# A change to a kernel

A Trainium2 kernel in raw Bass. Each change is traced through the code before it is run; then its result is given, and at the end why.

## The inputs

From the reference program:

~~~python
D_MODEL = 1024
BATCH = 1
SEQ = 256
DEPTH = 1
CTX_LEN = 256
GRID_W = 64
POOL_WINDOWS = (2, 4, 8, 16)
POOL_GROUPS = len(POOL_WINDOWS)
POOL_GROUP_DIM = 128
POOL_WIDTH = POOL_GROUPS * POOL_GROUP_DIM
GLA_HEADS = 4
GLA_DK = D_MODEL // 2
GLA_DV = D_MODEL
GLA_HK = GLA_DK // GLA_HEADS
GLA_HV = GLA_DV // GLA_HEADS
GLA_GATE_RANK = 16
GLA_GATE_NORMALIZER = 16.0
GLA_CHUNK = 64
N_BRANCHES = 2
IN_WIDTHS = (POOL_WIDTH, GLA_DK, GLA_DK, GLA_DV, GLA_DV, N_BRANCHES * D_MODEL, 2 * GLA_GATE_RANK)
IN_SPLITS = tuple(int(s) for s in np.cumsum(IN_WIDTHS)[:-1])
D_IN = int(sum(IN_WIDTHS))
N_GROUPS = 4
EXPERTS_PER_GROUP = 8
N_EXPERTS = N_GROUPS * EXPERTS_PER_GROUP
TOP_K_IN_GROUP = 2
D_EXPERT = D_MODEL // 2
MOD_CHUNKS = 6
EPS = 1e-6
DEPTH_2 = 2
HEAD_DIM = 64
N_MIXERS = 2
MOBA_HEADS = 16
MOBA_BLOCK = 256
MOBA_TOPK = 3
MOBA_Q_CHUNK = 32
DIL_GROUPS = ((128, 1), (512, 4), (2048, 16))
DIL_HEADS_PER_GROUP = 4
DIL_HEADS = DIL_HEADS_PER_GROUP * len(DIL_GROUPS)
def setup_inputs(seed=0):
    out = dict(first_inputs(seed))
    for name, value in second_inputs(seed + 1).items():
        if name != "x":
            out[name + "_2"] = value
    return out
def setup_inputs(seed=0):
    import zlib
    import numpy as np
    out = dict(_drawn_inputs(seed))
    spreads = {}
    factors = {'c_ctx': 3.33,
     'norm1_g': 3.456,
     'gla_a2_f': 3.613,
     'gla_a2_b': 3.747,
     'gla_onorm_g': 6.762,
     'pool_scale': 3.187,
     'router_grp_b': 64.0,
     'router_exp_b': 64.0,
     'norm2_g': 8.0}
    for name, (base, spread) in spreads.items():
        noise = np.random.default_rng([zlib.crc32(name.encode()), seed]).standard_normal(out[name].shape)
        drawn = base * np.exp(spread * noise) if base else spread * noise
        out[name] = jnp.asarray(drawn.astype(out[name].dtype))
    for name, factor in factors.items():
        out[name] = (out[name] * factor).astype(out[name].dtype)
    return out
~~~

## The kernel

This version passes the check below. Parts that the changes do not touch are left out, as marked.

~~~python
import numpy as np
import concourse.bass as bass
from concourse import mybir
from contextlib import ExitStack
P = 128
D = 1024
KT = D // P
T = 256
TT = T // P
CH = 64
NCH = T // CH
NH = 4
HV = 256
DK = NH * P
RANK = 16
POOLG = 4
WINDOWS = (2, 4, 8, 16)
NE, NG, EG = 32, 4, 8
DE = 512
FF = 4096
SLAB = 4096
# ... lines 22 to 28 left out
SLOTS = 32
CAP = SLOTS
SC_W = 384
def constants():
# ... lines 33 to 35 left out
    parts = {
# ... lines 37 to 41 left out
        "suf": (s > t) * inv, "pre": (s < t) * inv, "all": np.full((P, P), inv),
    }
    for g, w in enumerate(WINDOWS):
# ... lines 45 to 47 left out
        parts[f"pool{g}"] = inside / (hi - lo) - (s == t)
    freq = (1.0 / (10000.0 ** (np.arange(0, HD, 2, dtype=np.float32) / HD))).astype(np.float32)
    ang = np.arange(T, dtype=np.float32)[:, None] * freq[None, :]
# ... lines 51 to 57 stand in the diff
    at, cols, n = {}, [], 0
    for name, a in parts.items():
        a = np.asarray(a, np.float32)
        at[name] = (n, a.shape[1])
# ... lines 62 to 73 left out
CONST_AT, _ = constants()
# ... lines 75 to 85 left out
    kind, g = PRODUCTS[l][i]
    return (f"qkv{l}",) + divmod("qkv".index(kind) * GROUPS[l] + g, 2)
EXPERTS_PER_TURN = 4
# ... lines 89 to 96 stand in the diff
              ("w_in", 1): 3, ("w_in", 4): 0, ("mod", 5): 2, ("mod", 6): 3, ("mod", 7): 2, ("w_in", 0): 1, ("mod", 8): 3,
              ("mod", 9): 2, ("w_in", 5): 0, ("mod", 10): 3, ("mod", 11): 2, ("w_in", 6): 3, ("w_in", 7): 2, ("w_in", 8): 1,
              ("w_in", 9): 0, ("w_in", 10): 3, ("pool_br", 0): 2, ("gla_br", 0): 1, ("gla_br", 1): 0, ("w_o", 0): 3, ("w_o", 1): 2}
def slab_plan():
# ... lines 101 to 105 left out
    order += [("moe", s) for s in range(3 * NE)]
# ... lines 107 to 113 left out
def bank_plan():
# ... lines 115 to 142 left out
    for tt in range(TT):
        order += [("hT", 2 * tt, "A"), ("hT", 2 * tt + 1, "A"), ("router", tt, "A")]
    order += [("logits", 0, "V")]
    order += [("rank", 0, "V"), ("count", 0, "V")]
    order += [("moe", (turn, kind, j), o) for turn in range(TURNS) for kind, j, o in TURN]
    order += [("xT", (0, i), "V") for i in range(4)]
    for l in range(2):
        order += [("xT", (2 * l + 1, i), "V") for i in range(4)]
        order += [(f"ff{l}", i, "A") for i in range(FF // 256)]
        if l == 0:
            order += [("xT", (2, i), "V") for i in range(4)]
    return order
SLAB_AT = slab_plan()
_ORDER = bank_plan()
# ... lines 157 to 163 stand in the diff
    if _name == "moe":
        _slot = AHEAD_SLOTS[_s] if _s < AHEAD else MOE_SLOTS[(_s - AHEAD) % len(MOE_SLOTS)]
    elif _n < SLAB_AT["moe", 0]:
        _slot = MIXER_SLOT[_name, _s]
    else:
        _slot = RING - 1 - (_n - SLAB_AT["qkv0", 0]) % RING
# ... lines 170 to 198 left out
BANK_AT = {(name, i): n for n, (name, i, _) in enumerate(_ORDER)}
OWNER = [o for _, _, o in _ORDER]
def build(nc, a, out):
# ... lines 202 to 208 left out
    with ctx:
        def sem(name):
            return ctx.enter_context(nc.semaphore(name))
        def sb(name, shape):
            return ctx.enter_context(nc.sbuf_tensor(name, shape, F32))
        NC = sum(w for _, w in CONST_AT.values())
        const = sb("const", [P, NC])
        def C(name):
            o, w = CONST_AT[name]
            return const[:, o:o + w]
        ident, ones = C("ident"), C("ones")
# ... lines 220 to 236 stand in the diff
        sq = at(20 * K1, KT, T)
        squares = [at(o * K1, D) for o in (20, 21, 24, 25)]
        cT = at(22 * K1, KT, T)
# ... lines 240 to 247 left out
        xtok = at(28 * K1, TT, D)
        ctok = at(30 * K1, TT, D)
# ... lines 250 to 261 left out
        bc_g1, bc_sh2, bc_n2 = (at(o * K1, D) for o in (16, 17, 26))
        bc_gain2, bc_g2 = (at(ARENA - o * K1, D) for o in (1, 2))
        xres = at(22 * K1, TT, D)
        lgT = at(44 * K1 + 512, T)
        eq, key, one, two, next_ = (at(44 * K1 + 768 + TT * NE * i, TT, NG, EG) for i in range(5))
        m1, m2, km, geq, gkey, grp, gdiff, gexp, drop, w1_, w2_ = (at(45 * K1 + 128 + TT * NG * i, TT, NG) for i in range(11))
        gm, gkm, gsum = (at(45 * K1 + 256 + TT * i, TT) for i in range(3))
        tmp = at(28 * K1, TT, D)
        h2tok = at(30 * K1, TT, D)
        ttok = at(20 * K1, TT, D)
        o_ = 28 * K1
        pick = at(o_, TT, EXPERTS_PER_TURN * SLOTS)
# ... lines 274 to 284 stand in the diff
        dcol = at(44 * K1, TT, P)
        dcomb = at(44 * K1 + 256, T)
        def split_at(name, o, *dims):
            t = nc.alloc_sbuf_tensor_at(name, [P, int(np.prod(dims))], F32R, offset=arena_at + 4 * o)
            names = " ".join(f"x{i}" for i in range(len(dims)))
            return t[:, :].rearrange(f"p ({names}) -> p {names}", **{f"x{i}": d for i, d in enumerate(dims)})
        xhi = split_at("xhi", 18 * K1, KT, T)
        xlo = split_at("xlo", 16 * K1, KT, T)
        whi = split_at("whi", 24 * K1, WB, SLAB // 2)
        wlo = split_at("wlo", 28 * K1, WB, SLAB // 2)
        w3hi = split_at("w3hi", 36 * K1, SLAB // 2)
        w3lo = split_at("w3lo", 34 * K1, SLAB // 2)
        hres = at(20 * K1, TT, D)
        rsum_ = at(22 * K1, TT, D)
        fin_g = at(ARENA - K1, D)
        ln_mix = at(38 * K1, 2, D)
        ln_mlp = at(40 * K1, 2, D)
# ... lines 302 to 361 left out
        OPENED = 2
        ring = ctx.enter_context(nc.psum_tensor("ring", [P, RB, 512], F32))
        acc = ctx.enter_context(nc.psum_tensor("acc", [P, TT, D], F32))
        consts_in = sem("consts_in")
        lr_in = sem("gate_rank_weights_in")
        pool_in = sem("pool_weights_in")
        router_in = sem("router_weights_in")
        ident_in = sem("identity_in")
        rows_in = sem("rows_in")
        tokens_in = {"x": sem("x_in"), "ctx": sem("ctx_in")}
        masks_in = sem("masks_in")
        landed = [sem(f"slab_landed{i}") for i in range(AHEAD)]
        used = sem("slab_used")
        bank_full = sem("bank_full")
        freed = {"V": sem("bank_freed_by_vector"), "A": sem("bank_freed_by_scalar")}
        bc_in = sem("broadcast_rows_in")
        bc2_in = sem("later_broadcast_rows_in")
        fin_in = sem("final_gain_in")
        x_again = sem("x_in_again")
        ln_in = [sem("mix_norm_rows_in"), sem("mlp_norm_rows_in")]
# ... lines 382 to 388 stand in the diff
        d_full = sem("dense_bank_full")
        d_act = sem("dense_scalar_done")
# ... lines 391 to 397 stand in the diff
        def freed_by(g):
            return freed[OWNER[g]], sum(o == OWNER[g] for o in OWNER[:g + 1])
        def moved(eng, name, i):
            eng.wait_ge(*freed_by(BANK_AT[name, i]))
        m0 = BANK_AT["moe", (0, "x", 0)]
        def mod_slot(s):
            return mod_row[:, MODS.index(s) % 2 if s in MODS else s % 2, :]
        def z_bank(t, tt):
            return bank_of("z", t) if tt == 0 else acc[:, t // 2, 512 * (t % 2):512 * (t % 2) + 512]
        def turn_bank(kind, j):
            return ring[:, (m0 + TURN_AT[kind, j]) % RB, :]
        def turn_full(it, kind, j):
            return it * len(TURN) + (m0 + TURN_AT[kind, j] + 1)
        def turn_moved(eng, it, kind, j, back=0):
            g = TURN_AT[kind, j]
            o = TURN[g][2]
            per = sum(x[2] == o for x in TURN)
            before = sum(x == o for x in OWNER[:m0]) - back * per + sum(x[2] == o for x in TURN[:g + 1])
            eng.wait_ge(freed[o], it * per + before)
# ... lines 417 to 428 left out
        def half_of(h):
            name, s, u = HALVES[h]
            src = slab_source(name, s)
# ... lines 432 to 460 left out
        def rotated_by(l, i):
            return G["rope_read"], sum(kind != "v" for kind, _ in (PRODUCTS[0] * l + PRODUCTS[l][:i + 1]))
        def product_read(eng, l, i):
            kind, g = PRODUCTS[l][i]
            if kind == "v":
                eng.wait_ge(G["value_ready"], groups_before(l, g) + 1)
            else:
                eng.wait_ge(*rotated_by(l, i))
        def product_bank(i):
            return acc[:, 0, 512 * (i % 2):512 * (i % 2) + 512]
        def output_bank(l):
            return ring[:, 0, :] if l == 0 else acc[:, 1, 0:512]
        def cross_bank(l, g):
            return ring[:, 1 if l == 0 else 1 + g, :]
        def slab_freed(n):
            name, s = SLABS[n]
# ... lines 477 to 483 stand in the diff
                bank_use = {0: ("u", 1), 1: ("qT", 1), 2: ("kc", 1), 3: ("v", 3), 4: ("v", 7)}[s]
            else:
                bank_use = ("mod_rows", s) if name == "mod" else ("ypool", 3)
            return bank_full, BANK_AT[bank_use] + 1
# ... lines 488 to 509 left out
        def view(n, k, w):
            return slot[SLOT_OF[n]][:, 0:k * w].rearrange("p (k n) -> p k n", k=k)
        block = ctx.enter_context(nc.Block())
        @block.sync
        def _(sp):
            def load(n, src):
                if BEFORE[n] is not None:
                    sp.wait_ge(*slab_freed(BEFORE[n]))
                sp.dma_start(view(n, src.shape[1], src.shape[2]), src).then_inc(landed[SLOT_OF[n]], 16)
            def expert_source(j, e):
# ... lines 520 to 526 stand in the diff
                if SLOT_OF[n] in PARTS:
                    for i, part in enumerate(parted):
                        sp.dma_start(part, src[:, SLAB // 2 * i:SLAB // 2 * (i + 1)]).then_inc(landed[SLOT_OF[n]], 16)
                else:
                    sp.dma_start(slot[SLOT_OF[n]], src).then_inc(landed[SLOT_OF[n]], 16)
            sp.dma_start(const[:, 0:P + 2], a["consts"][:, 0:P + 2]).then_inc(ident_in, 16)
            for dst, name in ((ctok, "ctx"), (xtok, "x")):
                sp.dma_start(dst, a[name][0].rearrange("(a p) n -> p a n", p=P)).then_inc(tokens_in[name], 16)
            moe0, per, ring_ = SLAB_AT["moe", 0], 12, len(MOE_SLOTS)
            looped = AHEAD + ring_
            def spread(dst, row, landing):
                sp.dma_start(dst, row.unsqueeze(0).to_broadcast([P, D])).then_inc(landing, 16)
            for (name, s), n in SLAB_AT.items():
# ... lines 540 to 547 left out
                if (name, s) == ("mod", 4):
                    sp.wait_ge(G["h_ready"], KT)
# ... lines 550 to 553 left out
                if (name, s) == ("w_in", 0):
# ... lines 555 to 557 left out
                    sp.dma_start(rb[NG:NG + NE, :], a["router_exp_b"].rearrange("o n -> n o")).then_inc(router_in, 16)
                if (name, s) == ("gla_br", 1):
                    sp.wait_ge(bank_full, BANK_AT["gate", 7] + 1)
                    sp.dma_start(xres, a["x"][0].rearrange("(a p) n -> p a n", p=P)).then_inc(x_again, 16)
                if (name, s) == ("w_in", 8):
                    sp.wait_ge(bank_full, BANK_AT["y1", 1] + 1)
# ... lines 564 to 566 left out
                if n == SLAB_AT["qkv0", 0] + RING:
                    sp.wait_ge(G["flag_ready"], 1)
                    with sp.If(sp.value_load(flag[0:1, 0:1]) > 0):
                        with sp.Fori(0, NE) as e:
                            sp.wait_ge(d_used, e + 1)
                            for j in range(3):
                                src = expert_source(j, e)
# ... lines 574 to 607 left out
        def _(act):
# ... lines 609 to 618 left out
            for name, n in VEC_ROWS:
                o = COL[name][0]
                src = a[name]
                while len(src.shape) > 1:
                    src = src[0]
# ... lines 624 to 670 left out
            for j in (2, 3):
                p_ = slice(32 * j, 32 * j + RANK)
# ... lines 673 to 686 left out
            def value_tokens(i):
                s, j = divmod(i, 4)
                dst = (vx, vc)[j // 2]
# ... lines 690 to 761 left out
            def residual_square(tt, q, n):
                f = slice(512 * q, 512 * q + 512)
                act.wait_ge(G["x1_ready"], n)
                if n > 2:
                    act.wait_ge(G["ssq_half"], n - 2)
                act.activation(at(44 * K1 + 512 * tt, 512), xres[:, tt, f], ACT.Square, accum_out=lsum[:, tt, q:q + 1]).then_inc(G["ssq_half"], 1)
            def residual_std(tt):
                act.wait_ge(G["ssq_half"], tt + 3)
                act.activation(lss[:, tt:tt + 1], lsum[:, tt, 0:1], ACT.Identity, bias=lsum[:, tt, 1:2]).then_inc(G["ssq_ready"], 1)
                act.wait_ge(G["ssq_ready"], tt + 1)
                act.activation(lstd[:, tt:tt + 1], lss[:, tt:tt + 1], ACT.Sqrt, bias=oeps[:, 0:1], scale=1.0 / D).then_inc(G["lstd_ready"], 1)
            def h_turned(i):
                tt, q = divmod(i, 2)
                b = take("hT", i).rearrange("p (k t) -> p k t", k=4)
                act.activation(hT[:, 4 * q:4 * q + 4, tt * P:(tt + 1) * P], b, ACT.Copy).then_inc(freed["A"], 1)
            def logits_out(tt):
                b = take("router", tt)[0:NG + NE, 0:P]
                act.activation(lgT[0:NG + NE, tt * P:(tt + 1) * P], b, ACT.Identity, bias=rb[:, 0:1]).then_inc(freed["A"], 1)
            def token_rows(tt):
                dst = ttok[:, tt, :].rearrange("p (k r) -> p r k", k=KT)
                act.activation(dst, h2tok[:, tt, :].rearrange("p (r k) -> p r k", k=KT), ACT.Copy).then_inc(G["ttok_ready"], 1)
# ... lines 783 to 795 left out
            token_rows(0)
            token_rows(1)
            act.wait_ge(G["lg_diff"], 1)
# ... lines 799 to 814 stand in the diff
                    act.wait_ge(d_full, e * 5 + 1)
                    act.activation(dcomb, d_bank(0)[:, 0:T], ACT.Copy).then_inc(d_act, 1)
                    for i in range(2):
                        act.wait_ge(d_full, e * 5 + (2 + 2 * i))
                        act.activation(dsilu[:, 2 * i:2 * i + 2, :], d_bank(1 + 2 * i).rearrange("p (k t) -> p k t", k=2), ACT.Silu).then_inc(d_act, 1)
            def x_high(n, i):
                tt, q = divmod(i, 2)
                b = take("xT", (n, i)).rearrange("p (k t) -> p k t", k=4)
                act.activation(xhi[:, 4 * q:4 * q + 4, tt * P:(tt + 1) * P], b, ACT.Copy).then_inc(G["xhi_ready"], 1)
            def layer_std(n, tt):
                act.wait_ge(G["centred_sum"], TT * (n - 1) + tt + 1)
# ... lines 826 to 832 stand in the diff
                x_high(0, i)
            split_hi(MIXER_HALVES + 1)
            for l in range(2):
# ... lines 836 to 839 left out
                def value(g):
                    i = PRODUCTS[l].index(("v", g))
                    act.wait_ge(*finished(h0 + i))
                    if g >= 2 or l:
                        act.wait_ge(G["weighted_done"], groups_before(l, g - 2) + 1)
                    b = product_bank(i).rearrange("p (a n) -> p a n", a=TT)
                    act.activation(vt[:, g % 2, :, :], b, ACT.Copy).then_inc(G["value_ready"], 1)
                def exps(g, j):
                    h = GROUP * g + j
                    act.wait_ge(G["max_ready"], heads_before(l, g) + j + 1)
                    act.activation(sc[:, j, 0:P], sc[:, j, 0:P], ACT.Exp, bias=nmax[:, 0, h:h + 1], accum_out=ssum[:, 0, h:h + 1])
                    act.activation(sc[:, j, P:SC_W], sc[:, j, P:SC_W], ACT.Exp, bias=nmax[:, 1, h:h + 1],
                                   accum_out=ssum[:, 1, h:h + 1]).then_inc(G["exp_ready"], 1)
                def turned_out(g, j):
                    act.wait_ge(G["turned_done"], heads_before(l, g) + j + 1)
                    before = g - 1 if l == 0 else g - 2
                    if before >= 0 or l:
                        act.wait_ge(G["weighted_done"], groups_before(l, max(before, -1)) + 1)
                    act.activation(pT[g % 2 if l else 0][:, j, :], ring[:, j, 0:SC_W], ACT.Copy).then_inc(G["pT_ready"], 1)
# ... lines 859 to 867 left out
                def unscaled(g):
                    act.wait_ge(G["weighted_done"], groups_before(l, g) + 1)
                    act.activation(att[:, g, :, :], output_bank(l).rearrange("p (a n) -> p a n", a=TT), ACT.Copy).then_inc(G["att_ready"], 1)
                def high(g):
                    act.wait_ge(G["crossed_done"], groups_before(l, g) + 1)
# ... lines 873 to 945 left out
        def _(dve):
# ... lines 947 to 961 left out
                    dve.tensor_tensor(in_half(lo, 1), of_half(raw, 1), in_half(hi.bitcast(F32), 1), ALU.subtract).then_inc(G["split_ready"], 1)
                else:
                    dve.tensor_tensor(lo, raw, hi.bitcast(F32), ALU.subtract).then_inc(G["split_ready"], 1)
# ... lines 965 to 974 left out
            dve.tensor_copy(cols[:, :], b[:, 0:NVEC]).then_inc(freed["V"], 1)
# ... lines 976 to 981 left out
            def mod_bc(s):
                b = take("mod_bc", s)
                dst = (bc_g1, bc_sh2, bc_gain2, bc_g2)[s // 2 - 2][:, 512 * (s % 2):512 * (s % 2) + 512]
                if s == 4:
                    dve.wait_ge(bc_in, 16 * 4)
                dve.tensor_tensor(dst, b, dst, ALU.add).then_inc(freed["V"], 1)
# ... lines 988 to 992 left out
                    dve.tensor_scalar(src[:, tt, :], src[:, tt, :], nstd[:, TT * n + tt:TT * n + tt + 1], None, ALU.mult).then_inc(G["tn_ready"], 1)
# ... lines 994 to 996 left out
                dve.tensor_copy(xT[:, 4 * q:4 * q + 4, tt * P:(tt + 1) * P], b).then_inc(freed["V"], 1)
# ... lines 998 to 1008 left out
                    dve.tensor_scalar(hT[:, kt, :], xT[:, kt, :], scale1[:, 0, kt:kt + 1], mod[:, kt, 0:1], ALU.mult, ALU.add).then_inc(G["h_ready"], 1)
            b = take("lr", 0)
            for j in range(2):
                p_ = slice(32 * j, 32 * j + RANK)
# ... lines 1013 to 1019 left out
                    dve.tensor_scalar(L[:, 2 * j + tt, :], z_bank(j, tt), 0.0, None, ALU.min).then_inc(freed["V"] if tt == 0 else v_step, 1)
# ... lines 1021 to 1030 left out
                    dve.tensor_tensor(v, v, ez[half][:, 2 * (st % 2):2 * (st % 2) + 2, :], ALU.subtract).then_inc(G["L_ready"], 1)
# ... lines 1032 to 1071 left out
                dve.tensor_tensor(dst, src, f.unsqueeze(3).to_broadcast([P, NH, f.shape[2], CH]), ALU.mult).then_inc(G["keys_ready"], 1)
# ... lines 1073 to 1079 left out
                dve.tensor_copy(full_[:, :, end, :], queries[:, :, end, :]).then_inc(G["keys_ready"], 1)
# ... lines 1081 to 1087 left out
            dve.tensor_tensor(hlo, hT, hhi.bitcast(F32), ALU.subtract).then_inc(G["hlo_ready"], 1)
# ... lines 1089 to 1097 left out
                    dve.tensor_copy(cross[:, h % 2, d, far], b[:, d, far]).then_inc(freed["V"], 1)
                dve.wait_ge(v_step, n_step[0])
                for k in range(2):
                    dve.tensor_tensor(cross[:, h % 2, k, P * k:P * k + P], diagonal[:, 0, k, :], diagonal[:, 1, k, :], ALU.add).then_inc(G["cross_ready"], 1)
# ... lines 1102 to 1109 left out
                dve.tensor_tensor(v, v, orstd[:, tt, :].unsqueeze(2).to_broadcast([P, NH, HV]), ALU.mult).then_inc(G["on_ready"], 1)
# ... lines 1111 to 1135 left out
                    dve.tensor_tensor(glo, gT, ghi.bitcast(F32), ALU.subtract).then_inc(G["glo_ready"], 1)
# ... lines 1137 to 1147 left out
                dve.tensor_tensor(zlo[:, v, :], sq[:, v, :], zhi[:, v, :].bitcast(F32), ALU.subtract).then_inc(G["zlo_ready"], 1)
# ... lines 1149 to 1156 left out
                dve.tensor_tensor(z, z, v, ALU.add).then_inc(G["z_ready"], 1)
# ... lines 1158 to 1171 left out
            half = [slice(512 * q, 512 * q + 512) for q in range(2)]
# ... lines 1173 to 1177 left out
                dve.tensor_tensor(xres[:, tt, f], tmp[:, tt, f], xres[:, tt, f], ALU.add).then_inc(G["x1_ready"], 1)
# ... lines 1179 to 1184 left out
                    dve.scalar_tensor_tensor(h2tok[:, tt, f], tmp[:, tt, f], lrstd[:, tt:tt + 1], bc_sh2[:, f], ALU.mult, ALU.add).then_inc(G["ht_ready"], 1)
# ... lines 1186 to 1210 left out
            dve.tensor_tensor(gdiff, lgg, of_tiles(gm), ALU.subtract).then_inc(G["lg_diff"], 1)
# ... lines 1212 to 1218 left out
            dve.scalar_tensor_tensor(next_, one, -3.0e38, lge, ALU.mult, ALU.add).then_inc(freed["V"], 1)
# ... lines 1220 to 1227 left out
            dve.tensor_tensor(chosen[:, :, :].rearrange(by_group, g=NG), eq, of_groups(grp), ALU.mult).then_inc(G["chosen_ready"], 1)
            dve.tensor_tensor(m2, m2, m1, ALU.subtract).then_inc(G["lg_diff"], 1)
            slot_row = C("slot")
            def picked(it):
                slots = slot_row[:, 0:SLOTS].unsqueeze(1).unsqueeze(1).to_broadcast([P, TT, EXPERTS_PER_TURN, SLOTS])
                at_ = pos[:, :, bass.ds(it * EXPERTS_PER_TURN, EXPERTS_PER_TURN)].unsqueeze(3).to_broadcast([P, TT, EXPERTS_PER_TURN, SLOTS])
                dve.tensor_tensor(pick.rearrange("p a (j s) -> p a j s", s=SLOTS), slots, at_, ALU.is_equal).then_inc(G["pick_ready"], 1)
            def weighed(it):
                for j in range(EXPERTS_PER_TURN):
                    for tt in range(TT):
                        e_ = bass.ds(it * EXPERTS_PER_TURN + j, 1)
                        dve.tensor_scalar(put[:, j, tt, :], slot_row, pos[:, tt, e_], comb[:, tt, e_], ALU.is_equal,
                                          ALU.mult).then_inc(G["put_ready"], 1)
            rank = take("rank", 0)[:, 0:TT * NE].rearrange("p (a e) -> p a e", a=TT)
            dve.wait_ge(G["chosen_ready"], 1)
            dve.tensor_tensor(pos[:, :, 0:NE], rank, chosen[:, :, :], ALU.mult).then_inc(freed["V"], 1)
            moved(dve, "rank", 0)
            picked(0)
            dve.wait_ge(G["rexp_ready"], 2)
# ... lines 1247 to 1253 left out
            dve.tensor_tensor(comb[:, :, 0:NE].rearrange(by_group, g=NG), one, of_groups(grp), ALU.mult).then_inc(G["comb_ready"], 1)
            dve.wait_ge(G["comb_ready"], 1)
            weighed(0)
            step(dve.scalar_tensor_tensor(over[:, :, :], pos[:, :, 0:NE], float(CAP), comb[:, :, 0:NE], ALU.is_gt, ALU.mult))
            dve.tensor_reduce(n_over[:, 0:1], take("count", 0)[:, 0:NE], AX.X, ALU.max).then_inc(freed["V"], 1)
            moved(dve, "count", 0)
# ... lines 1260 to 1288 stand in the diff
                    dve.tensor_copy(dcol, over[:, :, bass.ds(e, 1)].to_broadcast([P, TT, P])).then_inc(G["dcol_ready"], 1)
                    dve.wait_ge(d_landed, e * 48 + 48)
                    w2 = dslab[2].rearrange("p (k n) -> p k n", k=4)
                    dve.tensor_tensor(w2, w2, bc_g2.unsqueeze(1).to_broadcast([P, 4, D]), ALU.mult).then_inc(d_vec, 1)
                    for i in range(2):
                        dve.wait_ge(d_act, e * 3 + (2 + i))
                        v = dsilu[:, 2 * i:2 * i + 2, :]
                        dve.tensor_tensor(v, v, dcomb.unsqueeze(1).to_broadcast([P, 2, T]), ALU.mult).then_inc(G["dsilu_scaled"], 1)
                        dve.wait_ge(G["dsilu_scaled"], e * 2 + (i + 1))
                        dve.wait_ge(d_full, e * 5 + (3 + 2 * i))
# ... lines 1299 to 1306 stand in the diff
                b = bank_of("xT", (n, i)).rearrange("p (k t) -> p k t", k=4)
                dve.wait_ge(G["xhi_ready"], 4 * n + i + 1)
                v = xhi[:, 4 * q:4 * q + 4, tt * P:(tt + 1) * P].bitcast(F32)
                dve.tensor_tensor(xlo[:, 4 * q:4 * q + 4, tt * P:(tt + 1) * P], b, v, ALU.subtract).then_inc(freed["V"], 1)
            dve.wait_ge(fin_in, 16)
            for tt in range(TT):
                rstd(1, tt)
                for f in half:
                    dve.scalar_tensor_tensor(hres[:, tt, f], acc[:, tt, f], lrstd[:, tt:tt + 1], fin_g[:, f], ALU.mult, ALU.mult).then_inc(G["ht_ready"], 1)
# ... lines 1316 to 1319 left out
            def layer_norm(n, rows_, landing):
                def residual(tt):
# ... lines 1322 to 1331 left out
                    dve.tensor_scalar(nmean[:, tt:tt + 1], lsum[:, tt, 0:1], lsum[:, tt, 1:2], -1.0 / D, ALU.add,
                                      ALU.mult).then_inc(G["centred_sum"], 1)
                def scaled(tt):
                    dve.wait_ge(G["centred_sum"], TT * (n - 1) + tt + 1)
                    for f in half:
                        step(dve.scalar_tensor_tensor(hres[:, tt, f], rsum_[:, tt, f], nmean[:, tt:tt + 1], rows_[:, 0, f], ALU.add, ALU.mult))
                def shifted(tt):
                    rstd(n + 1, tt)
                    for f in half:
                        dve.scalar_tensor_tensor(hres[:, tt, f], hres[:, tt, f], lrstd[:, tt:tt + 1], rows_[:, 1, f], ALU.mult,
                                                 ALU.add).then_inc(G["ht_ready"], 1)
# ... lines 1343 to 1352 left out
            for l in range(2):
                h0 = HALF_AT[f"qkv{l}", 0, 0]
                ct, st = (C(n).unsqueeze(1).to_broadcast([P, 2, T]) for n in ("cos", "sin"))
                def rotary(i):
# ... lines 1357 to 1363 left out
                    dst = rot[:, "qk".index(kind), :, :]
                    scale = HD ** -0.5 if kind == "q" else 1.0
                    dve.scalar_tensor_tensor(by_cos, b, scale, ct, ALU.mult, ALU.mult)
                    dve.scalar_tensor_tensor(by_sin, b, scale, st, ALU.mult, ALU.mult).then_inc(G["rope_read"], 1)
                    dve.wait_ge(*rotated_by(l, i))
                    dve.tensor_tensor(dst[:, 0, :], by_cos[:, 0, :], by_sin[:, 1, :], ALU.subtract)
                    dve.tensor_tensor(dst[:, 1, :], by_cos[:, 1, :], by_sin[:, 0, :], ALU.add).then_inc(G["rot_ready"], 1)
                def masked(g, j):
# ... lines 1372 to 1375 left out
                    dve.tensor_tensor(sc[:, j, :], ring[:, j, 0:SC_W], masks[:, g if l else 0, :], ALU.add).then_inc(G["masked"], 1)
# ... lines 1377 to 1380 left out
                    dve.tensor_reduce(nmax[:, 1, h:h + 1], sc[:, j, P:SC_W], AX.X, ALU.max, negate=True).then_inc(G["max_ready"], 1)
# ... lines 1382 to 1391 left out
                    dve.tensor_tensor(by_head(att[:, g % 3, :, :]), src, f, ALU.mult).then_inc(G["scaled_ready"], 1)
# ... lines 1393 to 1404 left out
                    dve.tensor_tensor(attlo[:, v, :], b, atthi[:, v, :].bitcast(F32), ALU.subtract).then_inc(G["attlo_ready"], 1)
# ... lines 1406 to 1452 left out
                    dve.tensor_tensor(grouped(f12), over_groups(least[:, :, :]), grouped(n12), ALU.subtract).then_inc(G["share_diff"], 1)
# ... lines 1454 to 1480 left out
                    dve.tensor_tensor(v, v, v, ALU.mult).then_inc(G["hid_ready"], 1)
# ... lines 1482 to 1486 left out
                    dve.tensor_copy(hi, v3).then_inc(G["hid_ready"], 1)
                    dve.wait_ge(G["hid_ready"], 3 * c + 2)
                    dve.tensor_tensor(hidlo[:, i % HB, :, :], v3, hi.bitcast(F32), ALU.subtract).then_inc(G["hid_ready"], 1)
# ... lines 1490 to 1498 left out
        def _(pe):
# ... lines 1500 to 1508 left out
            def full(ins):
                ins.then_inc(bank_full, 1)
            def done(ins):
                ins.then_inc(used, 1)
            def turn(name, i, src, tt, q):
# ... lines 1514 to 1543 left out
            def first_half(b, h, n):
                _, wh, wl = half_of(h)
                pe.wait_ge(G["whi_ready"], h + 1)
                for w, x in ((wh, xhi), (wh, xlo), (wl, xhi)):
                    if w is wl:
                        pe.wait_ge(G["split_ready"], h + 1)
                    for kt in range(KT):
# ... lines 1551 to 1554 left out
                        for j in range(2):
                            ins = pe.matmul(b[:, j * T:(j + 1) * T], w[:, kt, j * P:(j + 1) * P], x[:, kt, :],
                                            start=(w is wh and x is xhi and kt == 0 and j == 0), stop=(w is wl and kt == KT - 1),
                                            skip_group_check=True)
# ... lines 1559 to 1583 left out
            def mod_bc(s):
# ... lines 1585 to 1644 left out
            for tt in range(TT):
                for j in range(4):
                    p_ = slice(32 * j, 32 * j + RANK + 1)
# ... lines 1648 to 1706 left out
            def crossings(h):
                for d in range(2):
                    b = bank("sT", (h, d))
                    for n in range(NCH):
                        q_ = dec[:, 0, d, h, n * CH:(n + 1) * CH]
                        j = n if d == 0 else NCH - 1 - n
                        first = j * (j - 1) // 2 - (0 if d == 0 else n + 1)
# ... lines 1714 to 1782 left out
            def z_ready(kt):
# ... lines 1784 to 1806 left out
            pe.wait_ge(G["x1_ready"], 3)
# ... lines 1808 to 1822 left out
            pe.wait_ge(G["x1_ready"], 4)
            opened(1)
            pe.wait_ge(G["chosen_ready"], 1)
            b = bank("rank", 0)
            pe.matmul(b[:, 0:NE], C("upto"), chosen[:, 0, :], start=True, stop=True)
            pe.matmul(b[:, NE:2 * NE], C("upto"), chosen[:, 1, :], start=True, stop=False)
            full(pe.matmul(b[:, NE:2 * NE], ones, chosen[:, 0, :], start=False, stop=True))
            b = bank("count", 0)
            pe.matmul(b[:, 0:NE], ones, chosen[:, 0, :], start=True, stop=False)
            full(pe.matmul(b[:, 0:NE], ones, chosen[:, 1, :], start=False, stop=True))
            s0 = SLAB_AT["moe", 0]
            pe.wait_ge(G["ttok_ready"], 2)
            def experts(it, first):
                def t_bank(kind, j):
                    g = TURN_AT[kind, j] - RB
# ... lines 1838 to 1844 stand in the diff
                        pe.wait_ge(landed[at_slot], 16 * NTH[n] * PARTS.get(at_slot, 1))
# ... lines 1846 to 1854 stand in the diff
                    for kt in range(4):
                        for tt in range(TT):
                            f = (4 * q + kt) * P
# ... lines 1858 to 1873 stand in the diff
                            b = t_bank("w", q)
                            for i in range(2):
                                for tt in range(TT):
# ... lines 1877 to 1911 stand in the diff
                    pe.wait_ge(d_landed, e * 48 + 48)
                    pe.wait_ge(G["dcol_ready"], e + 1)
                    w1, w3 = (dslab[j].rearrange("p (k n) -> p k n", k=KT) for j in range(2))
# ... lines 1915 to 1931 left out
            for l in range(2):
                h0 = HALF_AT[f"qkv{l}", 0, 0]
                def project(i, kt):
                    kind, g = PRODUCTS[l][i]
                    if i == 0:
                        if kt == 0:
                            first_half(product_bank(0), h0, 2 * l).then_inc(G["projected"], 1)
# ... lines 1939 to 1943 left out
                    for j in range(2):
                        o, first, last = b[:, j * T:(j + 1) * T], kt == 0 and j == 0, kt == KT - 1
# ... lines 1946 to 1955 left out
                def scores(g):
# ... lines 1957 to 1962 left out
                    for tt, keys in ((0, P), (1, T)):
                        o = slice(P * tt, P * tt + keys)
                        for half in range(2):
                            for j in range(GROUP):
                                p_ = slice(32 * j, 32 * j + 32)
# ... lines 1968 to 1976 left out
                def weighted(g, j):
# ... lines 1978 to 1982 left out
                    b, p_ = output_bank(l), pT[g % 2 if l else 0][:, j, :]
# ... lines 1984 to 2114 left out
~~~

## The check

Each version is built for the chip and then run in the instruction-level simulator with its race detector on. The run must end, and the outputs must be finite and agree with the reference within bounds. A version can fail by a data race, a semaphore race, a deadlock, NaN or inf, wrong values, a read of memory that it has not written, or a refusal by the build. The simulator fills memory that was never written with NaN and refuses most reads of bytes that still belong to an earlier tile.

## Change 1, to the kernel above

~~~diff
--- before.py
+++ after.py
@@ -51,7 +51,6 @@
     parts["cos"] = np.tile(np.cos(ang).astype(np.float32).T, (4, 1))
     parts["sin"] = np.tile(np.sin(ang).astype(np.float32).T, (4, 1))
     parts["slot"] = np.broadcast_to(t % SLOTS + 1, (P, P))
-    parts["fold"] = (s % SLOTS) == (t % SLOTS)
     parts["selb"] = np.broadcast_to((s[:, :1] % 32 == 0) * 1.0, (P, P))
     parts["desc4"] = np.broadcast_to(np.arange(4, 0, -1.0), (P, 4))
     parts["desc8"] = np.broadcast_to(np.arange(8, 0, -1.0), (P, 8))
@@ -89,8 +88,7 @@
 TURNS = NE // EXPERTS_PER_TURN
 TURN = [("x", 0, "A"), ("x", 1, "V")]
 for _j in range(EXPERTS_PER_TURN):
-    TURN += [("up1", _j, "A"), ("up3", _j, "V")] + [("w", 0, "A"), ("w", 1, "V")] * (_j == 0)
-    TURN += [("t1", _j, "A"), ("t3", _j, "V"), ("down0", _j, "V"), ("down1", _j, "V")]
+    TURN += [("up", _j, "V")] + [("w", 0, "A"), ("w", 1, "V")] * (_j == 0) + [("down", _j, "V")]
 TURN_AT = {(kind, j): n for n, (kind, j, _) in enumerate(TURN)}
 MODS = (0, 2, 1, 3)
 MIXER_SLOT = {("mod", 0): 0, ("mod", 2): 1, ("mod", 1): 2, ("mod", 3): 3, ("w_in", 2): 0, ("w_in", 3): 1, ("mod", 4): 2,
@@ -157,7 +155,8 @@
 SLABS = list(SLAB_AT)
 RING, AHEAD = 4, 9
 MOE_SLOTS = (6, 1, 0, 3, 2, 7)
-AHEAD_SLOTS = MOE_SLOTS + (4, 5, 8)
+AHEAD_SLOTS = MOE_SLOTS + (5, 4, 8)
+EXPERT_SLABS = ("moe_w3", "moe_w1", "moe_w2")
 PARTS = {8: 2}
 SLOT_OF, NTH, BEFORE, _held = [], [], [], {}
 for _n, (_name, _s) in enumerate(SLABS):
@@ -220,17 +219,19 @@
         K1 = 1024
         ARENA = 45 * K1 + 9 * SC_W
         arena_at = -(-nc.sbuf_base // 32) * 32
-        slots_mem = sb("slots", [P, 16 * K1])
-        arena = sb("arena", [P, ARENA - 16 * K1])
+        LOW = 44 * K1
+        arena = sb("arena", [P, LOW])
+        above = sb("above", [P, ARENA - LOW])
         def at(o, *dims):
             n = int(np.prod(dims))
             assert o + n <= ARENA
             names = " ".join(f"x{i}" for i in range(len(dims)))
-            v = slots_mem[:, o:o + n] if o + n <= 16 * K1 else arena[:, o - 16 * K1:o - 16 * K1 + n]
+            v = arena[:, o:o + n] if o + n <= LOW else above[:, o - LOW:o - LOW + n]
             if len(dims) == 1:
                 return v
             return v.rearrange(f"p ({names}) -> p {names}", **{f"x{i}": d for i, d in enumerate(dims)})
-        slot = [at(SLAB * i, SLAB) for i in range(RING)] + [at(o * K1, SLAB) for o in (32, 36, 24, 40)]
+        slot_at = [SLAB * i for i in range(RING)] + [o * K1 for o in (32, 36, 24, 40)]
+        slot = [at(o, SLAB) for o in slot_at]
         parted = [at(16 * K1, SLAB // 2), at(22 * K1, SLAB // 2)]
         xT = at(16 * K1, KT, T)
         hT = at(18 * K1, KT, T)
@@ -274,11 +275,11 @@
         put = at(o_ + 256, EXPERTS_PER_TURN, TT, P)
         putT = at(o_ + 1280, EXPERTS_PER_TURN, T)
         xs = at(o_ + 2304, KT, EXPERTS_PER_TURN, SLOTS)
-        h1 = at(o_ + 3328, DE)
-        s1 = at(o_ + 3840, 4, SLOTS)
+        gain = at(o_ + 3328, D // 4)
+        hid = at(o_ + 3584, P)
+        s1 = at(o_ + 3840, P)
         hidT = at(o_ + 3968, 4, SLOTS)
-        h3 = at(44 * K1, DE)
-        ys = at(44 * K1 + 512, D)
+        ys = at(44 * K1, D // 4)
         dslab = [at((30 + 4 * j) * K1, SLAB) for j in range(3)]
         dhid = at(42 * K1, 4, T)
         dsilu = at(43 * K1, 4, T)
@@ -382,7 +383,6 @@
         summed = sem("accumulated_half_done")
         acc_full = sem("token_tile_accumulated")
         acc_final = sem("experts_accumulated")
-        used0 = sem("expert_added_to_first_tile")
         column_done = sem("first_columns_of_second_tile_accumulated")
         d_landed = sem("dense_slabs_landed")
         d_used = sem("dense_expert_used")
@@ -391,7 +391,7 @@
         d_vec = sem("dense_hidden_ready")
         v_step = sem("vector_step")
         a_step = sem("scalar_step")
-        names = "x1_ready ssq_ready lstd_ready centred_sum ht_ready hid_ready hhi_ready hlo_ready ghi_ready glo_ready zhi_ready zlo_ready abs_ready L_ready lr_ones whi_ready split_ready xhi_ready xlo_ready atthi_ready chosen_ready flag_ready pick_ready put_ready dcol_ready dsilu_scaled scol_zero scol_ready square_ready nstd_ready tn_ready mod_ready c_ready z2_ready exp1_ready lr_part keys_ready cross_ready h_ready ez_ready ostd_ready on_ready z_ready lg_diff rexp_ready comb_ready ssq_half out_stored eps_ready ttok_ready projected rope_read rot_ready value_ready scored masked max_ready exp_ready turned_done pT_ready weighted_done att_ready share_diff share_exp scaled_ready crossed_done attlo_ready".split()
+        names = "x1_ready ssq_ready lstd_ready centred_sum ht_ready hid_ready hhi_ready hlo_ready ghi_ready glo_ready zhi_ready zlo_ready abs_ready L_ready lr_ones whi_ready split_ready xhi_ready xlo_ready atthi_ready chosen_ready flag_ready pick_ready put_ready dcol_ready dsilu_scaled scol_zero scol_ready square_ready nstd_ready tn_ready mod_ready c_ready z2_ready exp1_ready lr_part keys_ready cross_ready h_ready ez_ready ostd_ready on_ready z_ready lg_diff rexp_ready comb_ready ssq_half out_stored eps_ready ttok_ready gain_ready s1_ready hidT_ready put_done projected rope_read rot_ready value_ready scored masked max_ready exp_ready turned_done pT_ready weighted_done att_ready share_diff share_exp scaled_ready crossed_done attlo_ready".split()
         G = {n: sem(n) for n in names}
         def bank_of(name, i):
             return ring[:, BANK_AT[name, i] % RB, :]
@@ -477,7 +477,7 @@
             if name == "moe":
                 e, j = divmod(s, 3)
                 turn, e = divmod(e, EXPERTS_PER_TURN)
-                return bank_full, BANK_AT["moe", (turn, ("up1", "up3", "down1")[j], e)] + 1
+                return bank_full, BANK_AT["moe", (turn, ("up", "up", "down")[j], e)] + 1
             if (name, s, 0) in HALF_AT:
                 return G["split_ready"], max(h for h, (nm, s_, _) in enumerate(HALVES) if (nm, s_) == (name, s)) + 1
             if name == "w_in":
@@ -520,7 +520,7 @@
                 w = a[("moe_w1", "moe_w3", "moe_w2")[j]][0]
                 return w[bass.ds(e, 1), :, :].rearrange("e (k p) n -> p (e k) n", p=P)
             def expert_rows(j, e):
-                w = a[("moe_w1", "moe_w3", "moe_w2")[j]][0]
+                w = a[EXPERT_SLABS[j]][0]
                 return w[bass.ds(e, 1), :, :].rearrange("e (p k) n -> p (e k n)", p=P)
             def load_expert(n, j, e):
                 src = expert_rows(j, e)
@@ -799,16 +799,21 @@
             act.activation(gexp, gdiff, ACT.Exp).then_inc(G["rexp_ready"], 1)
             act.wait_ge(G["lg_diff"], 2)
             act.activation(drop, m2, ACT.Exp).then_inc(G["rexp_ready"], 1)
+            moved(act, "mod_bc", 11)
+            act.wait_ge(G["ttok_ready"], 2)
+            for g in range(4):
+                p_ = slice(32 * g, 32 * g + 32)
+                act.activation(gain[p_, :], bc_g2[p_, D // 4 * g:D // 4 * (g + 1)], ACT.Copy).then_inc(G["gain_ready"], 1)
             with act.Fori(0, TURNS) as it:
-                def out_of(kind, j, dst, b, func=ACT.Copy):
+                def out_of(kind, j, dst, b):
                     act.wait_ge(bank_full, turn_full(it, kind, j))
-                    act.activation(dst, b, func).then_inc(freed["A"], 1)
+                    act.activation(dst, b, ACT.Copy).then_inc(freed["A"], 1)
                 out_of("x", 0, xs[:, 0:4, :, :], turn_bank("x", 0).rearrange("p (k j s) -> p k j s", k=4, j=EXPERTS_PER_TURN))
                 for j in range(EXPERTS_PER_TURN):
-                    out_of("up1", j, h1.rearrange("p (f r) -> p r f", f=4), turn_bank("up1", j).rearrange("p (r f) -> p r f", f=4))
+                    act.wait_ge(bank_full, turn_full(it, "up", j))
+                    act.activation(s1, turn_bank("up", j)[:, 0:P], ACT.Silu).then_inc(G["s1_ready"], 1)
                     if j == 0:
                         out_of("w", 0, putT[:, 0:2, :], turn_bank("w", 0).rearrange("p (j t) -> p j t", j=2))
-                    out_of("t1", j, s1, turn_bank("t1", j).rearrange("p (k s) -> p k s", k=4)[:, :, 0:SLOTS], ACT.Silu)
             act.wait_ge(G["flag_ready"], 1)
             with act.If(act.value_load(flag[0:1, 0:1]) > 0):
                 with act.Fori(0, NE) as e:
@@ -826,7 +831,7 @@
                 token_std(n + 1, tt, rsum_[:, tt, :], squared[1 - n % 2], 1, bias=nmean[:, tt:tt + 1])
             square_roots()
             for tt in range(TT):
-                act.wait_ge(acc_final, tt + 1)
+                act.wait_ge(acc_final, 1)
                 token_std(1, tt, acc[:, tt, :], squared[1], 0)
             split_hi(MIXER_HALVES)
             for i in range(4):
@@ -1260,29 +1265,28 @@
             dve.tensor_scalar(flag[:, :], n_over[:, 0:1], float(CAP), None, ALU.is_gt).then_inc(G["flag_ready"], 1)
             dve.wait_ge(G["flag_ready"], 1)
             overflow = dve.value_load(flag[0:1, 0:1])
+            dve.wait_ge(G["gain_ready"], 4)
             with dve.Fori(0, TURNS) as it:
                 def out_of(kind, j, dst, b):
                     dve.wait_ge(bank_full, turn_full(it, kind, j))
                     dve.tensor_copy(dst, b).then_inc(freed["V"], 1)
                 out_of("x", 1, xs[:, 4:8, :, :], turn_bank("x", 1).rearrange("p (k j s) -> p k j s", k=4, j=EXPERTS_PER_TURN))
                 for j in range(EXPERTS_PER_TURN):
-                    out_of("up3", j, h3.rearrange("p (f r) -> p r f", f=4), turn_bank("up3", j).rearrange("p (r f) -> p r f", f=4))
+                    by_row = "p (r f) -> p f r"
+                    dve.wait_ge(G["s1_ready"], it * EXPERTS_PER_TURN + (j + 1))
+                    dve.tensor_tensor(hid.rearrange("p (f r) -> p f r", f=4), s1.rearrange(by_row, f=4),
+                                      turn_bank("up", j)[:, P:2 * P].rearrange(by_row, f=4), ALU.mult).then_inc(freed["V"], 1)
+                    turn_moved(dve, it, "up", j)
+                    dve.transpose(hidT.rearrange("p f s -> p (f s)"), hid).then_inc(G["hidT_ready"], 1)
                     if j == 0:
                         out_of("w", 1, putT[:, 2:4, :], turn_bank("w", 1).rearrange("p (j t) -> p j t", j=2))
-                    dve.wait_ge(bank_full, turn_full(it, "t3", j))
-                    turn_moved(dve, it, "t1", j)
-                    b = turn_bank("t3", j).rearrange("p (k s) -> p k s", k=4)[:, :, 0:SLOTS]
-                    dve.tensor_tensor(hidT, s1, b, ALU.mult).then_inc(freed["V"], 1)
-                    for half_ in range(2):
-                        dve.wait_ge(bank_full, turn_full(it, f"down{half_}", j))
-                        f = slice(512 * half_, 512 * half_ + 512)
-                        dve.tensor_tensor(ys[:, f], turn_bank(f"down{half_}", j), bc_g2[:, f], ALU.mult).then_inc(freed["V"], 1)
+                    dve.wait_ge(bank_full, turn_full(it, "down", j))
+                    dve.tensor_tensor(ys, turn_bank("down", j)[:, 0:D // 4], gain, ALU.mult).then_inc(freed["V"], 1)
                     if j == 0:
                         picked(it + 1)
                         weighed(it + 1)
-            dve.wait_ge(used0, NE)
+            dve.wait_ge(G["put_done"], 8 * NE)
             with dve.If(overflow > 0):
-                dve.wait_ge(used, OPENED + NE)
                 dve.sem_inc(d_used, 1)
                 with dve.Fori(0, NE) as e:
                     dve.wait_ge(d_used, e + 1)
@@ -1299,8 +1303,6 @@
                         b = d_bank(2 + 2 * i).rearrange("p (k t) -> p k t", k=2)
                         dve.tensor_tensor(dhid[:, 2 * i:2 * i + 2, :], v, b, ALU.mult).then_inc(d_vec, 1)
                 dve.wait_ge(d_used, NE + 1)
-            dve.sem_inc(acc_final, 1)
-            dve.wait_ge(used, OPENED + NE)
             dve.sem_inc(acc_final, 1)
             def x_low(n, i):
                 tt, q = divmod(i, 2)
@@ -1838,7 +1840,7 @@
                     prev = TURN[g]
                     turn_moved(pe, it, prev[0], prev[1], back=int(g < 0))
                     return turn_bank(kind, j)
-                def t_slab(j, part, k, w):
+                def arrived(j, part):
                     n = s0 + 3 * j + part + (0 if first else 3 * EXPERTS_PER_TURN)
                     at_slot = SLOT_OF[n]
                     if first:
@@ -1846,9 +1848,16 @@
                     else:
                         turns_later = 16 * 3 * EXPERTS_PER_TURN // len(MOE_SLOTS)
                         pe.wait_ge(landed[at_slot], it * turns_later + (16 * NTH[n] - turns_later))
+                    return at_slot
+                def up_slabs(j):
+                    at3, at1 = (slot_at[arrived(j, part)] for part in range(2))
+                    both = arena[:, at1:2 * at3 - at1].rearrange("p (s n) -> p s n", s=2)
+                    return [[both[:, :, DE * kt + P * g:DE * kt + P * (g + 1)] for g in range(4)] for kt in range(KT)]
+                def down_slab(j):
+                    at_slot = arrived(j, 2)
                     parts = parted if at_slot in PARTS else [slot[at_slot]]
-                    rows_ = k // len(parts)
-                    return [p_[:, w * i:w * i + w] for p_ in parts for i in range(rows_)]
+                    rows_ = [p_[:, D * i:D * (i + 1)] for p_ in parts for i in range(4 // len(parts))]
+                    return [[w[:, D // 4 * g:D // 4 * (g + 1)] for g in range(4)] for w in rows_]
                 pe.wait_ge(G["pick_ready"], it + 1)
                 for q in range(2):
                     b = t_bank("x", q)
@@ -1858,16 +1867,16 @@
                             ins = pe.matmul(b[:, kt * P:(kt + 1) * P], ttok[:, tt, f:f + P], pick[:, tt, :], start=(tt == 0), stop=(tt == 1))
                     full(ins)
                 for j in range(EXPERTS_PER_TURN):
-                    for part, kind in enumerate(("up1", "up3")):
-                        w = t_slab(j, part, KT, DE)
-                        b = t_bank(kind, j)
-                        if j == 0 and part == 0:
-                            turn_moved(pe, it, "x", 0)
-                            turn_moved(pe, it, "x", 1)
-                        for kt in range(KT):
-                            g = kt % 4
-                            ins = pe.matmul(b[32 * g:32 * g + 32, :], xs[:, kt, j, :], w[kt], start=(kt < 4), stop=(kt >= 4))
-                        full(ins)
+                    w = up_slabs(j)
+                    b = t_bank("up", j)
+                    if j == 0:
+                        turn_moved(pe, it, "x", 0)
+                        turn_moved(pe, it, "x", 1)
+                    for kt in range(KT):
+                        for g in range(4):
+                            o = b[32 * g:32 * g + 32, 0:2 * P].rearrange("p (s f) -> p s f", s=2)
+                            ins = pe.matmul(o, xs[:, kt, j, :], w[kt][g], start=(kt == 0), stop=(kt == KT - 1))
+                    full(ins)
                     if j == 0:
                         pe.wait_ge(G["put_ready"], it * 8 + 8)
                         for q in range(2):
@@ -1877,35 +1886,26 @@
                                     o = i * T + tt * P
                                     ins = pe.transpose(b[:, o:o + P], put[:, 2 * q + i, tt, :], ident)
                             full(ins)
-                    for src, kind, up in ((h1, "t1", "up1"), (h3, "t3", "up3")):
-                        turn_moved(pe, it, up, j)
-                        b = t_bank(kind, j)
-                        for f in range(4):
-                            ins = pe.matmul(b[:, f * P:f * P + SLOTS], src[:, f * P:(f + 1) * P], C("fold")[:, 0:SLOTS], start=True, stop=True)
-                        full(ins)
-                    w = t_slab(j, 2, 4, D)
-                    turn_moved(pe, it, "t3", j)
-                    for half in range(2):
-                        b = t_bank(f"down{half}", j)
-                        for f in range(4):
-                            ins = pe.matmul(b[32 * f:32 * f + 32, :], hidT[:, f, :], w[f][:, 512 * half:512 * half + 512], start=True, stop=True)
-                        full(ins)
-                    turn_moved(pe, it, "down0", j)
+                    w = down_slab(j)
+                    b = t_bank("down", j)
+                    pe.wait_ge(G["hidT_ready"], it * EXPERTS_PER_TURN + (j + 1))
+                    for f in range(4):
+                        for g in range(4):
+                            ins = pe.matmul(b[32 * g:32 * g + 32, 0:D // 4], hidT[:, f, :], w[f][g], start=(f == 0), stop=(f == 3))
+                    full(ins)
                     turn_moved(pe, it, "w", j // 2)
-                    for half in range(2):
-                        f = slice(512 * half, 512 * half + 512)
-                        if half == 1:
-                            turn_moved(pe, it, "down1", j)
-                        for tt in range(TT):
-                            ins = pe.matmul(acc[:, tt, f], putT[:, j, tt * P:(tt + 1) * P], ys[:, f], start=False, stop=True, skip_group_check=True)
-                            if half == 1 and tt == 0:
-                                ins.then_inc(used0, 1)
-                    done(ins)
+                    turn_moved(pe, it, "down", j)
+                    for i in range(2):
+                        if not first or j or i:
+                            pe.wait_ge(G["put_done"], it * 8 * EXPERTS_PER_TURN + (8 * j + 4 * i))
+                        for g in range(4):
+                            tt, p_ = (g + i) % 2, slice(32 * g, 32 * g + 32)
+                            pe.matmul(acc[:, tt, D // 4 * g:D // 4 * (g + 1)], putT[p_, j, tt * P:(tt + 1) * P], ys[p_, :],
+                                            start=False, stop=True, skip_group_check=True).then_inc(G["put_done"], 1)
             experts(0, True)
             with pe.Fori(0, TURNS - 1) as turn_:
                 experts(turn_ + 1, False)
-            turn_moved(pe, TURNS - 1, "down0", EXPERTS_PER_TURN - 1)
-            turn_moved(pe, TURNS - 1, "down1", EXPERTS_PER_TURN - 1)
+            turn_moved(pe, TURNS - 1, "down", EXPERTS_PER_TURN - 1)
             pe.wait_ge(G["flag_ready"], 1)
             with pe.If(pe.value_load(flag[0:1, 0:1]) > 0):
                 with pe.Fori(0, NE) as e:
~~~

### Trace

1. The diff, hunk by hunk.
- Constant `fold` is dropped.
- `TURN` becomes x0, x1, then per expert `up` (V), w0/w1 at j=0, `down` (V): 12 banks a turn instead of 28.
- `AHEAD_SLOTS` ends (5, 4, 8); slabs load in the order w3, w1, w2.
- `arena` holds 0..44K, `above` the rest; `slot_at` = 0, 4K, 8K, 12K, 32K, 36K, 24K, 40K.
- New buffers `gain` (256) and `hid` (128); `s1` (128) is reshaped and `ys` (256) moves to 44K.
- `used0` goes; `gain_ready`, `s1_ready`, `hidT_ready`, `put_done` come.
- `slab_freed` uses the up, up, down banks.
- ACT: the `gain` copies, Silu straight from the up bank, `acc_final` waits all 1.
- DVE: `hid` product, `dve.transpose`, `ys`, final wait on `put_done`.
- PE: `up_slabs`, `down_slab`, column-tiled up and down matmuls, row-tiled put matmuls; `done(ins)` removed.

2. Arena split. Does a view straddle 44K? `dsilu` at 43K and slot 7 (40K + 4096) end at exactly 44K, so they fall in `arena`. `ys`, `dcol` and `lgT` start at or above 44K. The two tensors still sum to `ARENA`, and `arena_at` is taken before the first. Lines 240 to 247, 250 to 261 and 302 to 361 are left out. The printed views fit.

3. Slot pairs. `both = arena[:, at1:2*at3 - at1]` needs at3 > at1.
- First turn, slabs 0 to 8 use slots 6, 1, 0, 3, 2, 7, 5, 4, 8; slabs 9 to 11 use 6, 1, 0.
- Expert 0: at3 = 24K, at1 = 4K, range 4K..44K, halves at 4K and 24K.
- Expert 1: 12K, 8K. Expert 2: 36K, 32K, range 32K..40K. Expert 3: as expert 0.
- Later turns use n = 12 + 3j + part. Slab 12 gives (12−9)%6 = 3, slot 3, then slot 2; slab 15 gives slot 6, then slot 1.

All ranges end within 44K. The step between halves is at most 20480 elements, under the 32768 at which the Trainium skill, "SBUF — State Buffer", reports the 16-bit step field failing. It stays inside the 45056-element row. s=0 is w1 and s=1 is w3.

4. Values of up. Quadrant g gets `[32 slots, 2, 128]` from columns `DE*kt + P*g`. `start=(kt == 0)` falls once on each quadrant, and a start clears only the quadrants it writes, so four groups share the bank safely. Partition 32g+slot, column c holds feature 128g+c; columns 0:128 are w1 (Silu into `s1`), 128:256 are w3.

5. Values of down. `hid[p, f*32+r] = s1[p, 4r+f] * up3[p, 4r+f]`, with one PSUM input and one SBUF input. The 32×32 block transpose gives `hidT[32g+r, f, slot]` = feature 128g+4r+f = 4p+f for p = 32g+r. The w2 slab is laid `(p k)` with k=4, so row 4p+f sits at partition p, chunk f. For slot 8 (expert 2) `parted` gives chunks 0,1 and 2,3. The contraction is consistent. `gain[32g.., c] = bc_g2[.., 256g+c]` matches `ys` in quadrant g.

6. Values of put. `slot` is `t % SLOTS + 1`, so `putT` repeats its 32 slots in each quadrant; `putT[p_]` and `ys[p_]` start on the same partition. Round 0 covers (g, tt) = (0,0), (1,1), (2,0), (3,1); round 1 covers the other four. All eight blocks of `acc` get one addition.

7. Do two row tiles meet in a bank? The Trainium skill, "PSUM — Partial Sum Buffer", forbids different row tiles writing one bank at once. `acc[:, tt]` is two banks. Round 0 writes banks tt0-low, tt1-low, tt0-high, tt1-high, all distinct; round 1 likewise. Between rounds stands `pe.wait_ge(G["put_done"], it*32 + 8j + 4i)`: 4 for (0,0,1), 8 for (0,1,0), 32 at turn 1, and 7·32+24+4 = 252 last, each equal to the puts already issued. DVE waits for 8·32 = 256, the total. That wait closes it.

8. `s1` reuse. ACT's write for j+1 follows up(j+1) full. PE issues that after `hidT_ready` ≥ 4it+j+1, which follows DVE's read of `s1`. DVE reads the up bank only after `s1_ready`, so ACT and DVE never share it, and the V free implies ACT is finished. Ordered.

9. `hid`, `hidT`, `ys`, `putT`.
- Write of `hid` then transpose: `turn_moved(dve, it, "up", j)` waits for the product.
- The next `hid` write follows `s1_ready`, up(j+1), and PE's wait on `hidT_ready`.
- The next transpose follows DVE's own wait on down(j) full, so `hidT` has been read.
- `ys` for j+1 follows down(j+1) full; those matmuls come after puts j, and the Trainium skill, "TensorE: Matmul & The Clock Gate", states matmuls complete in program order. Further, up(j+1) full sits between, and PE waited on `put_done` for round 0.
- `putT` of the next turn follows w full, also later on PE than the puts.
- `picked(it+1)` and `weighed(it+1)` follow down(0) full, after the x matmuls and the transposes.

10. `gain` over old bytes. It lies at 28K+3328, inside `h2tok` (30K..32K), as do `hid` and `s1`. ACT waits `ttok_ready` 2, so `token_rows` has read it. PE's hT turns read tokens before ACT's `h_turned` and `logits_out`, which `lg_diff` follows. `moved(act, "mod_bc", 11)` covers `bc_g2` (s = 10, 11). DVE waits `gain_ready` 4. `ys` at 44K..44K+256 overlaps the `residual_square` scratch, finished by `ssq_half` long before. The swap of slots 4 and 5 changes only which slab lands there; the waits in lines 170 to 198 and 574 to 607 are left out.

11. Bank counts. `TURN` indices: x0 0, x1 1, up0 2, w0 3, w1 4, down0 5, up1 6, ..., down3 11. PE calls `full` in that order; 12 per turn. `freed["A"]` gets 2 per turn (x0, w0), matching two A entries. `freed["V"]` gets x1, w1, 4 up, 4 down = 10, in list order. `turn_bank` ignores `it`, so 12 must be a multiple of `RB`, whose line is left out. `acc` takes 4 of 8 banks, `ring[:, j]` needs up to 4, and 28 was a multiple, so RB = 4 fits and divides 12. Bank up0 waits on down3 of the previous turn, w1 on x0, down0 on x1: all earlier, no cycle. The `load` of slab s+6 waits on the bank full of slab s, reachable without it. SP's loop over later turns is left out.

12. Removed waits. `done(ins)` no longer raises `used` by NE. Both printed waits on `OPENED + NE` are removed with it; `put_done` 256 replaces them before `d_used` and `acc_final`. `acc_final` now reaches 1 only, and ACT waits 1 for both tiles. No printed line waits on `used` or on `acc_final` 2 later. The printed split, projection and norm code counts on `G` semaphores. Semaphores grow by a net three. After `put_done` 256, ACT and DVE reading `acc` are chained by `rstd(1, tt)`, and tiles 0 and 1 occupy different banks.

13. Weighing. No printed line gives a fault: layouts, counts and orders all close. The riskiest new access is the row-tiled accumulation into `acc`, closed by the `(g + i) % 2` bank choice and the `put_done` wait between rounds. What remains rests on omitted lines (SP's slab loop, later users of `used` or `acc_final`) and on the build taking the three-dimensional matmul operands. The forecast is a pass.

Verdict before the run: it passes the check (chance of passing: 70 in 100).

### Result

The version passed the check. It also gave the right result on a Trainium2 chip.

## Why change 1 passed

A near version was refused for a read of bytes that belong to another tensor:

~~~text
RuntimeError: Attempt to read data for sbuf tensor slabs_50 (id: 10) accessed memory that's potentially conflicting with
  - slots (line 212, 
~~~

From that version to this one (the hunks that bear on the fault; 4 others are left out):

~~~diff
--- before.py
+++ after.py
@@ -220,11 +220,12 @@
         ARENA = 45 * K1 + 9 * SC_W
         arena_at = -(-nc.sbuf_base // 32) * 32
-        slots_mem = sb("slots", [P, 16 * K1])
-        arena = sb("arena", [P, ARENA - 16 * K1])
+        LOW = 44 * K1
+        arena = sb("arena", [P, LOW])
+        above = sb("above", [P, ARENA - LOW])
         def at(o, *dims):
             n = int(np.prod(dims))
             assert o + n <= ARENA
             names = " ".join(f"x{i}" for i in range(len(dims)))
-            v = slots_mem[:, o:o + n] if o + n <= 16 * K1 else arena[:, o - 16 * K1:o - 16 * K1 + n]
+            v = arena[:, o:o + n] if o + n <= LOW else above[:, o - LOW:o - LOW + n]
             if len(dims) == 1:
                 return v
@@ -288,6 +290,4 @@
             names = " ".join(f"x{i}" for i in range(len(dims)))
             return t[:, :].rearrange(f"p ({names}) -> p {names}", **{f"x{i}": d for i, d in enumerate(dims)})
-        xs = nc.alloc_sbuf_tensor_at("xs", [P, KT, EXPERTS_PER_TURN, SLOTS], F32, offset=arena_at + 4 * (28 * K1 + 2304))
-        slabs = nc.alloc_sbuf_tensor_at("slabs", [P, 44 * K1], F32, offset=arena_at)
         xhi = split_at("xhi", 18 * K1, KT, T)
         xlo = split_at("xlo", 16 * K1, KT, T)
@@ -1852,5 +1852,5 @@
                 def up_slabs(j):
                     at3, at1 = (slot_at[arrived(j, part)] for part in range(2))
-                    both = slabs[:, at1:2 * at3 - at1].rearrange("p (s n) -> p s n", s=2)
+                    both = arena[:, at1:2 * at3 - at1].rearrange("p (s n) -> p s n", s=2)
                     return [[both[:, :, DE * kt + P * g:DE * kt + P * (g + 1)] for g in range(4)] for kt in range(KT)]
                 def down_slab(j):
~~~

The most fragile access is `both` in `up_slabs`: one matmul operand covering two slab slots. For expert 0 these are slot 1 at 4K (w1) and slot 6 at 24K (w3), range 4K..44K, on both sides of the old 16K boundary between `slots_mem` and `arena`.

The near version kept that split and read the pair through a second tensor, `slabs = nc.alloc_sbuf_tensor_at("slabs", [P, 44 * K1], F32, offset=arena_at)`. The slab DMAs land in `slot[...]`, views from `at()`, so they wrote `slots` and `arena`, while PE read `slabs`. The message names the pair: a read of `slabs_50` "potentially conflicting with" `slots`. The rule comes from the message: the simulator refuses most reads under one tensor name of bytes that belong to another. The addresses and the `landed` waits were the same, so this is likely a refusal by the checker only; the near version on a chip is not run.

`LOW = 44 * K1` and `arena = sb("arena", [P, LOW])` put all eight slots (slot 7 ends at 44K) in one tensor, and `both = arena[:, at1:2 * at3 - at1]` reads under the name the DMAs wrote.

The other risk, row tiles sharing an `acc` bank, which the Trainium skill's "PSUM — Partial Sum Buffer" forbids, is held by `(g + i) % 2` and the `put_done` wait.

The trace in hindsight. Steps 3, 7 and 12 decided it. Step 3 checked bounds and stride of `both`, but never asked under which tensor name the slabs were written, the point the near run exposes.

Step 9 is loose: "up(j+1) full sits between" holds within a turn only; after j = 3 the next is up(0) of the following turn, with the same effect.

Step 11 names a wrong bank: with `RB` = 4, `t_bank("up", 0)` takes `TURN[2 - 4]`, which is up3 of the previous turn; down3 is what w0 waits on. Its "slab s+6" also holds only from slab 15 on, since slabs 9 to 14 take the slots of slabs 0 to 5. Both waits are still on earlier work, so its conclusion of no cycle stands.

Steps 2, 10, 11 and 12 rested on left-out lines; `RB` = 4 was inferred. The result settles those: no straddling view broke, SP's slab loop ends, no later wait starves on `used` or `acc_final`, and the build takes the three-dimensional operands. The chip run gave right values.

To carry over. When a change makes one operand span buffers that were allocated separately, check that the read uses the same tensor name under which the DMAs wrote those bytes; a second tensor laid over them with `alloc_sbuf_tensor_at` was refused here, one enlarged tensor was not.
